# A change to a kernel

A Trainium2 kernel in raw Bass. Each change is traced through the code before it is run; then its result is given, and at the end why.

## The inputs

From the reference program:

~~~python
D_MODEL = 1024
BATCH = 1
SEQ = 256
DEPTH = 2
N_EVEN = (DEPTH + 1) // 2
N_ODD = DEPTH // 2
D_FF = 2816
N_MOD = 9
EPS = 1e-6
ATT_HEADS = 4
ATT_QK_DIM = 64
ATT_V_DIM = 2 * ATT_QK_DIM
QK_COLS = ATT_HEADS * 2 * ATT_QK_DIM
ATT_WIDTH = ATT_HEADS * ATT_V_DIM
Q_BLOCK = 128
POOL_WINDOWS = (2, 4, 8, 16)
POOL_GROUPS = len(POOL_WINDOWS)
POOL_WIDTH = D_MODEL // 2
POOL_GROUP_DIM = POOL_WIDTH // POOL_GROUPS
AB_IN_WIDTH = 2 * QK_COLS + ATT_WIDTH + POOL_WIDTH
MIX_WIDTH = ATT_WIDTH + POOL_WIDTH
CONV_WIDTH = D_MODEL
CONV_K = 3
DEPTH_2 = 1
ROPE_THETA = 500000.0
NORM_EPS = 1e-6
MLA_HEADS = 8
MLA_NOPE = 64
MLA_ROPE = 32
MLA_V = 64
KV_LORA = 4 * MLA_V
Q_LORA = 3 * KV_LORA
ATTN_Q_BLOCK = 128
MOBA_HEADS = 8
MOBA_HD = 64
MOBA_ROT = MOBA_HD // 4
MOBA_BLOCK = 256
MOBA_TOPK = 3
MOBA_Q_CHUNK = 32
N_GROUPS = 4
EXPERTS_PER_GROUP = 8
N_EXPERTS = N_GROUPS * EXPERTS_PER_GROUP
EXPERT_TOPK = 2
EXPERT_FF = 256
EXPERT_BLOCK = 256
IN_WIDTH = sum(IN_SPLITS)
def setup_inputs(seed=0):
    out = dict(first_inputs(seed))
    for name, value in second_inputs(seed + 1).items():
        if name != "x":
            out[name + "_2"] = value
    return out
def setup_inputs(seed=0):
    import zlib
    import numpy as np
    out = dict(_drawn_inputs(seed))
    spreads = {}
    factors = {'qk_norm_g': 3.026,
     'lambda_q1': 8.0,
     'attn_norm_2': 8.0,
     'q_norm_2': 8.0,
     'kv_norm_2': 8.0,
     'ffn_norm_2': 4.344,
     'b_router_group_2': 7.728,
     'b_router_expert_2': 8.0,
     'final_norm_2': 2.805}
    for name, (base, spread) in spreads.items():
        noise = np.random.default_rng([zlib.crc32(name.encode()), seed]).standard_normal(out[name].shape)
        drawn = base * np.exp(spread * noise) if base else spread * noise
        out[name] = jnp.asarray(drawn.astype(out[name].dtype))
    for name, factor in factors.items():
        out[name] = (out[name] * factor).astype(out[name].dtype)
    return out
~~~

## The kernel

This version passes the check below. Parts that the changes do not touch are left out, as marked.

~~~python
from contextlib import ExitStack
import numpy as np
import concourse.bass as bass
from concourse import mybir
F32 = mybir.dt.float32
F32R = mybir.dt.float32r
ALU = mybir.AluOpType
ACT = mybir.ActivationFunctionType
AX_X = mybir.AxisListType.X
P = 128
T = 256
D = 1024
# ... lines 13 to 57 left out
def constants():
    parts, at = [], {}
    def put(name, a):
        a = np.asarray(a, np.float32)
        full = np.zeros((P, a.shape[1]), np.float32)
# ... lines 63 to 69 left out
    moba = np.zeros((P, P))
# ... lines 71 to 75 left out
    mla = np.zeros((P, MLA_ROPE))
# ... lines 77 to 87 left out
    c, s = np.ones((P, T)), np.zeros((P, T))
# ... lines 89 to 94 left out
    c, s = np.ones((P, T)), np.zeros((P, T))
# ... lines 96 to 106 left out
ROWS = {}
# ... lines 108 to 113 left out
def build(nc, a, const_dram, out):
# ... lines 115 to 118 left out
    with ctx:
# ... lines 120 to 126 left out
        def sem(name):
            if name not in sem_of:
                sem_of[name] = ctx.enter_context(nc.semaphore(name))
            return sem_of[name]
# ... lines 131 to 152 left out
        zeros = sb("zeros", [P, P], F32R)
# ... lines 154 to 169 left out
        def col(name, k=0, n=1):
            o, _ = ROWS[name]
# ... lines 172 to 213 left out
        ps = ctx.enter_context(nc.psum_tensor("ps", [P, 8, 512], F32))
# ... lines 215 to 277 left out
        def _(sp):
# ... lines 279 to 298 left out
            o, _ = ROWS["lam"]
# ... lines 300 to 418 left out
        def _(pool):
# ... lines 420 to 425 left out
            pool.memset(zeros[:, :].bitcast(F32), 0.0).then_inc(sem("zeros_ready"), 1)
# ... lines 427 to 432 left out
            for g, w in enumerate((2, 4, 8, 16)):
                h = w // 2
                link(pool.tensor_tensor(dst[:, g:4, 16:PADT], src[:, g:4, 16:PADT], src[:, g:4, 16 - h:PADT - h], ALU.add))
                o, _ = const_at["inv_count"]
# ... lines 437 to 448 left out
        def _(pe):
            wait = Tally(pe)
            freed = {}
            def own(bank):
                if bank in freed:
                    pe.wait_ge(*freed.pop(bank))
# ... lines 455 to 460 left out
                pe.matmul(o, wh, xl, start=False, stop=False, skip_group_check=shared)
                return pe.matmul(o, wl, xh, start=False, stop=stop, skip_group_check=shared)
            turn = [0, 0, 0]
            def slot_ready(s):
                turn[s] += 1
                pe.wait_ge(split[s], turn[s])
            def feature_major(s, outs, nk, m, xh, xl, k0_=0, step=None, ready=None):
                cols = widths[s][turn[s] - 1] // nk
                wh = whi[s][:, 0:nk * cols].rearrange("p (k n) -> p k n", k=nk)
                wl = wlo[s][:, 0:nk * cols].rearrange("p (k n) -> p k n", k=nk)
                for n, o in enumerate(outs):
                    c = slice(n * (step or m), n * (step or m) + m)
                    for j in range(nk):
                        k = j
                        if ready and n == 0:
                            ready(j)
                        mm = three(o, wh[:, k, c], wl[:, k, c], xh[:, k0_ + k, :], xl[:, k0_ + k, :], j == 0, j == nk - 1)
                mm.then_inc(used[s], 1)
            def first_two():
                def product(s, k, m):
                    c = slice(k * 2 * P + m * P, k * 2 * P + (m + 1) * P)
                    return three(ps[:, s, m * T:(m + 1) * T], whi[s][:, c], wlo[s][:, c], hhi[:, k, :], hlo[:, k, :],
                                 k == 0, k == KT - 1)
                for k in range(KT):
                    wait("h_ready")
                    for s in range(2):
                        product(s, k, 0)
                for s in range(2):
                    for k in range(KT):
                        mm = product(s, k, 1)
                    mm.then_inc(used[s], 1)
            def first_units(freed_by):
                for s in range(2):
                    slot_ready(s)
                    own(s)
                first_two()
                for s in range(2):
                    frees(s, freed_by[s])
            def bank_pair(b, m=P):
                return [ps[0:m, b, 0:T], ps[0:m, b, T:2 * T]]
            def one_tile(s, n, o, xh=hhi, xl=hlo):
                for k in range(KT):
                    c = slice(k * 2 * P + n * P, k * 2 * P + (n + 1) * P)
                    mm = three(o, whi[s][:, c], wlo[s][:, c], xh[:, k, :], xl[:, k, :], k == 0, k == KT - 1)
                return mm
            def linear(stage, u, freed_by=None, xh=hhi, xl=hlo, ready=None, b=None):
                s, b = u % 3, u % 2 if b is None else b
                slot_ready(s)
                own(b)
                feature_major(s, bank_pair(b), KT, P, xh, xl, ready=ready)
                if freed_by:
                    frees(b, freed_by)
            def token_major(stage, u, freed_by):
                s, b = u % 3, u % 2
                slot_ready(s)
                own(b)
                wh = whi[s][:, :].rearrange("p (k n) -> p k n", k=KT)
                wl = wlo[s][:, :].rearrange("p (k n) -> p k n", k=KT)
                for t in range(2):
                    tt = slice(t * P, t * P + P)
                    for k in range(KT):
                        o = ps[:, b, t * T:(t + 1) * T]
                        pe.matmul(o, hhi[:, k, tt], wh[:, k, :], start=(k == 0), stop=False)
                        pe.matmul(o, hhi[:, k, tt], wl[:, k, :], start=False, stop=False)
                        mm = pe.matmul(o, hlo[:, k, tt], wh[:, k, :], start=False, stop=(k == KT - 1))
                mm.then_inc(used[s], 1)
                frees(b, freed_by)
            wait("x_landed", 16)
            wait("const_landed", 16)
            for k in range(KT):
                for t in range(2):
                    mm = pe.transpose(ps[:, 2 + k // 2, (k % 2) * T + t * P:(k % 2) * T + (t + 1) * P],
                                      xin[:, t, k * P:(k + 1) * P], ident)
                if k % 2:
                    mm.then_inc(sem("xT_ready"), 1)
            wait("rows_landed", 16 * 17)
            pe.transpose(ps[:, 7, 0:NROWS], vrows[0:NROWS, :], ident[0:NROWS, 0:NROWS])
            for l in range(2):
                mm = pe.transpose(ps[:, 7, P + 72 * l:P + 72 * l + 72], brows[:, l, :], ident[0:72, 0:72])
            mm.then_inc(sem("vcols_ready"), 1)
# ... lines 541 to 547 stand in the diff
                for k in range(KT):
                    if k % 2 == 0:
                        wait("sq_ready")
# ... lines 551 to 556 stand in the diff
                if r == 0:
                    if not isinstance(v_before, int) or v_before > 0:
                        pe.wait_ge(sem("mod_ready"), v_before)
                for kk in range(2):
                    k = 2 * r + kk
                    for j in range(4):
                        mm = pe.matmul(ps[32 * j:32 * j + 32, 6, 0:T], cact[:, k:k + 1].to_broadcast([P, 32]),
                                       ada_raw[:, i, kk * D + j * T:kk * D + (j + 1) * T],
                                       start=(k == 0), stop=(k == KT - 1))
                mm.then_inc(ada_used[i], 1)
            def ada_turn(v):
                pe.wait_ge(sem("adarow_ready"), v + 1)
                for b in range(2):
                    mm = pe.transpose(ps[:, 6, T + b * P:T + (b + 1) * P], adarow[:, b * P:(b + 1) * P], ident)
                mm.then_inc(sem("adacol_ready"), 1)
                if isinstance(v, int):
                    freed[6] = (sem("mod_ready"), v + 1)
            def ada_reduce(v, n):
                pe.wait_ge(ada_used[1], v * 2 + 2)
                pe.wait_ge(sem("mod_ready"), v)
                for j in range(4):
                    mm = pe.matmul(ps[32 * j:32 * j + 32, 6, 0:T], ones[:, 0:32], adasum[:, j * T:(j + 1) * T],
                                   start=True, stop=True)
                mm.then_inc(sem("ada_reduced"), 1)
            def ada_half(v, half):
                for r in (2 * half, 2 * half + 1):
                    ada_quarter(r, 2 * v + half, v)
            def ada_vector(v):
                ada_half(v, 0)
                ada_half(v, 1)
            wait("cact_ready")
            ada_half(0, 0)
            pe.wait_ge(sem("lam_exp"), 1)
            norm_sums()
            ada_half(0, 1)
            ada_turn(0)
            ada_vector(1)
            ada_turn(1)
            def chunked(stage, layer_v=None, nv=5):
                b0, ch, count = first[stage], chunk0[stage], NCH
                def gate(c):
                    pe.wait_ge(split[0], c + b0[0] + 1)
                    if not (isinstance(c, int) and c + ch == 0):
                        pe.wait_ge(sem("silu_done"), c + ch)
                    halves(0, ps[:, 0, :])
                def up(c):
                    pe.wait_ge(split[1], c + b0[1] + 1)
                    if not (isinstance(c, int) and c + ch == 0):
                        pe.wait_ge(sem("hid_done"), c + ch)
                    halves(1, ps[:, 1, :])
                def halves(s, o):
                    wh = whi[s][:, :].rearrange("p (k n) -> p k n", k=KT)
                    wl = wlo[s][:, :].rearrange("p (k n) -> p k n", k=KT)
                    for m in range(2):
                        for k in range(KT):
                            mm = three(o[:, m * T:(m + 1) * T], wh[:, k, m * P:(m + 1) * P], wl[:, k, m * P:(m + 1) * P],
                                       hhi[:, k, :], hlo[:, k, :], k == 0, k == KT - 1)
                    mm.then_inc(used[s], 1)
                def down(c, parity, last=False):
                    if last:
                        wait("last_split")
                    else:
                        pe.wait_ge(split[2], c + b0[2] + 1)
                    pe.wait_ge(sem("hid_split"), c + ch + 1)
                    wh = whi[2][:, :].rearrange("p (k n) -> p k n", k=2)
                    wl = wlo[2][:, :].rearrange("p (k n) -> p k n", k=2)
                    for m in range(KT):
                        if last and m == 4:
                            pe.wait_ge(split[2], c + b0[2] + 1)
                        o = ps[:, 2 + m // 2, (m % 2) * T:(m % 2 + 1) * T]
                        for k in range(2):
                            mm = three(o, wh[:, k, m * P:(m + 1) * P], wl[:, k, m * P:(m + 1) * P],
                                       hidhi[parity][:, k, :], hidlo[parity][:, k, :], False, last and k == 1, shared=True)
                        if last and m in (1, 3, 5):
                            mm.then_inc(sem("out_pair"), 1)
                        if m == 3 and not last:
                            mm.then_inc(sem("down_half"), 1)
                    mm.then_inc(used[2], 1)
                for o in range(16):
                    pe.matmul(ps[:, 2 + o // 4, (o % 4) * P:(o % 4 + 1) * P], zeros[:, :], zeros[:, :], start=True, stop=True)
                pe.wait_ge(split[0], b0[0] + 1)
                if ch:
                    pe.wait_ge(sem("silu_done"), ch)
                pe.wait_ge(split[1], b0[1] + 1)
                if ch:
                    pe.wait_ge(sem("hid_done"), ch)
                first_two()
                def pair(i, v=None):
                    for half in range(2):
                        c = i * 2 + half
                        gate(c + 1)
                        up(c + 1)
                        if v is not None and half:
                            ada_reduce(v, i + weighed[stage])
                        down(c, half)
                    if v is not None:
                        ada_turn(v)
                pairs = (count - 1) // 2
                if layer_v is None:
                    nv = 0
                else:
                    with pe.Fori(0, nv) as i:
                        pair(i, i + layer_v)
                if nv < pairs:
                    with pe.Fori(nv, pairs) as i:
                        pair(i)
                down(count - 1, (count - 1) % 2, last=True)
                for s in range(3):
                    turn[s] = b0[s] + count
            wait("zeros_ready")
            chunked("ffn0", 2)
            def square_sums(weights, i, b, n=2 * T, start=True, stop=True, o=0):
                own(b)
                return pe.matmul(ps[:, b, o:o + n], weights, sq[:, i, 0:n], start=start, stop=stop)
            def qk_sums(i):
                wait("sq_done")
                square_sums(c_("halves"), i % 2, 7).then_inc(sem("stat_ready"), 1)
                frees(7, "stat_read")
            def scores(i, q, k):
                b = 2 + i % 4
                own(b)
                pe.matmul(ps[:, b, 0:P], q[:, 0:P], k[:, 0:P], start=True, stop=True)
                pe.matmul(ps[:, b, P:3 * P], q[:, P:2 * P], k[:, 0:2 * P], start=True, stop=True).then_inc(sem("scores_ready"), 1)
                frees(b, "exp_done")
            def probs_turn(e):
                own(7)
                wait("probs_ready")
                for j in range(3):
                    mm = pe.transpose(ps[:, 7, j * P:(j + 1) * P], exps[:, e, j * P:(j + 1) * P], ident)
                mm.then_inc(sem("turned"), 1)
                frees(7, "probsT_ready")
            def values(i, o, v):
                wait("probsT_ready")
                p = probsT[:, i % 2, :]
                pe.matmul(o, v[0], p[:, 0:T], start=True, stop=False)
                return pe.matmul(o[:, P:T], v[1], p[:, T:3 * P], start=False, stop=True)
            def diff_scores(h):
# ... lines 694 to 700 stand in the diff
                    linear("mix0", u, "sq_done" if u < 4 else "pool_in_ready")
                elif u < 2:
                    pass
                else:
                    token_major("mix0", u, "v_ready")
                if u in (2, 3):
                    ada_half(7, u - 2)
                if u == 4:
                    ada_turn(7)
                if u in (5, 7):
                    ada_half(8, (u - 5) // 2)
                if 1 <= u <= 4:
                    qk_sums(u - 1)
                if u == 6:
                    wait("qk_ready", 4)
                    diff_scores(0)
            wait("v_ready", 2)
            for h in range(5):
                if h < 3:
                    diff_scores(h + 1)
                if h == 0:
                    ada_turn(8)
                if h < 4:
                    probs_turn((2 * h) % 4)
                if h == 4:
                    own(2)
                    wait("o_read")
                    square_sums(ones, 0, 2).then_inc(sem("stat_ready"), 1)
                    frees(2, "stat_read")
                if h:
                    g = h - 1
                    if g % 2 == 0:
                        own(6)
                    mm = values(g, ps[:, 6, (g % 2) * T:(g % 2 + 1) * T], [v0[:, t, g * P:(g + 1) * P] for t in range(2)])
                    if g % 2:
                        mm.then_inc(sem("o_ready"), 1)
                        frees(6, "o_read")
                if h == 3:
                    wait("pooled")
                    wait("small_landed", 16 * 8)
                    for j in range(2):
                        own(j)
                        for g in range(2):
                            mm = pe.matmul(ps[:, j, g * T:(g + 1) * T], poolw[:, 2 * j + g, :], pool_d[:, 2 * j + g, :], start=True, stop=True)
                        mm.then_inc(sem("pool_out"), 1)
                        frees(j, "pool_read")
            def open_bank(b):
                own(b)
                for o in range(4):
                    pe.matmul(ps[:, b, o * P:(o + 1) * P], zeros[:, :], zeros[:, :], start=True, stop=True)
            def output_part(s, b, k, xh, xl, last=False):
                for m in range(2):
                    c = slice(k * 2 * P + m * P, k * 2 * P + (m + 1) * P)
                    mm = three(ps[:, b, m * T:(m + 1) * T], whi[s][:, c], wlo[s][:, c], xh[:, k, :], xl[:, k, :],
                               False, last, shared=True)
                if last:
                    mm.then_inc(used[s], 1)
            for s, b in ((2, 0), (0, 1)):
                open_bank(b)
                slot_ready(s)
                for k in range(4, 8):
                    if b == 0 and k % 2 == 0:
                        wait("mix_split")
                    output_part(s, b, k, mhi, mlo)
                if b == 0:
                    own(3)
                    wait("o_read")
                    square_sums(ones, 1, 3).then_inc(sem("stat_ready"), 1)
                    frees(3, "stat_read")
            for s, b in ((2, 0), (0, 1)):
                for k in range(4):
                    if b == 0 and k % 2 == 0:
                        wait("mix_split")
                    output_part(s, b, k, mhi, mlo, last=(k == 3))
                frees(b, "x_ready")
            for u in (10, 11):
                linear("mix0", u, "x_ready", mhi, mlo)
# ... lines 778 to 795 stand in the diff
                wait("rope_in")
                if r == 0:
                    mm = pe.matmul(ps[64:96, b, 0:T], c_("swap_mla", slice(64, 96)), krope[64:96, :], start=True, stop=True)
                elif r < 5:
                    src = q0[:, 2 * (r - 1):2 * r, :] if r < 3 else k0[:, 2 * (r - 3):2 * (r - 2), :]
                    mm = pe.matmul(ps[:, b, :], c_("swap_moba"), src, start=True, stop=True)
                else:
                    mm = pe.matmul(ps[64:96, b, :], c_("swap_mla", slice(64, 96)), qA[64:96, 2 * (r - 5):2 * (r - 4), :],
                                   start=True, stop=True)
                mm.then_inc(sem("rope_swapped"), 1)
                frees(b, "rope_read")
            def latent_sums(j):
                wait("sq_done")
                b = 7 if j < 3 else 6
                if j in (0, 3):
                    own(b)
                for n in range(2):
                    mm = pe.matmul(ps[:, b, 0:T], ones, sq[:, j % 2, n * T:(n + 1) * T],
                                   start=(j in (0, 3) and n == 0), stop=(j >= 2 and n == 1))
                mm.then_inc(sem("sums_done"), 1)
                if j >= 2:
                    frees(b, "stat_read")
            first_units(("sq_done", "sq_done"))
            for u in range(4):
                if u > 1:
                    linear("blk2", u, "sq_done")
                if u:
                    latent_sums(u - 1)
            slot_ready(1)
            own(0)
            feature_major(1, [ps[0:MLA_Q, 0, 0:T]], KT, MLA_Q, hhi, hlo)
            frees(0, "rope_in")
            latent_sums(3)
            linear("blk2", 5, "rope_in")
            rope(0)
            for u in range(6, 9):
                linear("blk2", u, "rope_in")
                rope(u - 5)
            token_major("blk2", 9, "v_ready")
            rope(4)
            token_major("blk2", 10, "v_ready")
            slot_ready(2)
            wait("latent_split", 2)
            wh = whi[2][:, :].rearrange("p (k h n) -> p k h n", k=2, h=MLA_H)
            wl = wlo[2][:, :].rearrange("p (k h n) -> p k h n", k=2, h=MLA_H)
            for h in range(MLA_H):
                for k in range(2):
                    three(ps[:, 2 + h // 2, (h % 2) * T:(h % 2 + 1) * T], wh[:, k, h, :], wl[:, k, h, :],
                          mhi[:, 6 + k, :], mlo[:, 6 + k, :], k == 0, k == 1)
            for t in range(2):
                own(t)
                tt = slice(t * P, t * P + P)
                for k in range(2):
                    pe.matmul(ps[:, t, :], mhi[:, 6 + k, tt], wh[:, k, :, 64:], start=(k == 0), stop=False)
                    pe.matmul(ps[:, t, :], mhi[:, 6 + k, tt], wl[:, k, :, 64:], start=False, stop=False)
                    mm = pe.matmul(ps[:, t, :], mlo[:, 6 + k, tt], wh[:, k, :, 64:], start=False, stop=(k == 1))
                frees(t, "ukv_v_read")
            mm.then_inc(used[2], 1)
            for u in UQ_UNITS:
                s, b = u % 3, u % 2
                slot_ready(s)
                own(b)
                feature_major(s, bank_pair(b, MLA_Q), QL // P, MLA_Q, mhi, mlo)
                frees(b, "rope_in")
                if u > UQ_UNITS[0]:
                    rope(5 + u - UQ_UNITS[0] - 1)
            rope(8)
            wait("ukv_k_read", 1)
            wait("v_ready", 2)
            wait("roped", 5)
            def head(i):
                if i < MOBA_H:
                    r = slice(64 * (i % 2), 64 * (i % 2) + 64)
                    scores(i, q0[r, i // 2, :], k0[r, i // 2, :])
                else:
                    if i == MOBA_H:
                        wait("roped", 4)
                    scores(i, qA[0:MLA_Q, i - 8, :], kA[0:MLA_Q, i - 8, :])
            head(0)
            head(1)
            for i in range(17):
                if i + 2 < 16:
                    head(i + 2)
                if i < 16:
                    u, n = 16 + i // 2, i % 2
                    if n == 0:
                        slot_ready(u % 3)
                        own(u % 2)
# ... lines 884 to 888 left out
                if i:
                    h = i - 1
                    if h % 2 == 0:
                        own(6)
# ... lines 893 to 899 left out
            for j in range(2):
                for which in range(2):
# ... lines 902 to 905 left out
                    own(b)
                    own(b + 1)
# ... lines 908 to 923 left out
            norm_sums()
            own(7)
            pe.matmul(ps[0:NG + NE, 7, 0:T], brout[:, :], ones[0:1, 0:1].to_broadcast([1, T]), start=True, stop=False)
# ... lines 927 to 1056 left out
            norm_sums()
# ... lines 1058 to 1064 left out
        def _(act):
# ... lines 1066 to 1092 left out
                act.activation(root[:, o:o + n], ps[:, b, 0:n], ACT.Sqrt, bias=eps[:, 0:1], scale=1.0 / width).then_inc(sem("stat_read"), 1)
# ... lines 1094 to 1265 left out
                    act.activation(root[:, 0:T], ps[:, 7, 0:T], ACT.Sqrt, bias=eps, scale=1.0 / QL).then_inc(sem("stat_read"), 1)
                if u == 5:
                    wait("sums_done")
                    act.activation(root[:, T:2 * T], ps[:, 6, 0:T], ACT.Sqrt, bias=eps, scale=1.0 / KVL).then_inc(sem("stat_read"), 1)
# ... lines 1270 to 1388 left out
        def _(dve):
# ... lines 1390 to 1445 left out
            def ada_mod(v):
# ... lines 1447 to 1449 left out
                dve.tensor_tensor(modv[:, sl].rearrange("p (j b) -> p j b", j=4), src,
                                  bada[:, sl].rearrange("p (j b) -> p j b", j=4), ALU.add).then_inc(sem("mod_ready"), 1)
# ... lines 1452 to 1461 left out
            def norm(gain, shift, scale=None, final=False, vectors=0, inverted=False, slot=None):
                if scale is not None:
                    dve.wait_ge(sem("mod_ready"), vectors)
# ... lines 1465 to 1487 left out
            norm(ng(0, 0), mod(0, 0), mod(0, 1), vectors=2, inverted=True)
# ... lines 1489 to 1547 left out
            def add_output(stage, scale=None, half=False, vectors=0):
                if half:
                    dve.wait_ge(sem("mod_ready"), vectors)
# ... lines 1551 to 1580 left out
            add_output("ffn0", mod(0, 2), half=True, vectors=3)
            norm(ng(0, 1), mod(0, 3), mod(0, 4), vectors=5)
# ... lines 1583 to 1594 left out
            def negative_max(i):
# ... lines 1596 to 1598 left out
                link(dve.tensor_tensor(diag, diag, causal.rearrange("p (o n) -> p o n", o=1).to_broadcast([P, 2, P]), ALU.add))
# ... lines 1600 to 1642 left out
            norm(ng(0, 2), mod(0, 6), mod(0, 7), vectors=8)
            refill(2)
            chunked("ffn1", 9)
            add_output("ffn1", mod(0, 8), half=True, vectors=9)
            norm(ng(1, 0), mod(1, 0), mod(1, 1), vectors=11)
            refill(2)
            chunked("ffn2", 14, 4)
            add_output("ffn2", mod(1, 2), half=True, vectors=12)
            norm(ng(1, 1), mod(1, 3), mod(1, 4), vectors=18)
# ... lines 1652 to 1677 left out
            norm(ng(1, 2), mod(1, 6), mod(1, 7), vectors=18, slot=0)
            chunked("ffn3")
            add_output("ffn3", mod(1, 8), half=True, vectors=18)
# ... lines 1681 to 1683 left out
            def both(t, rows):
                return t[rows, :].rearrange("p (o t) -> p o t", o=1).to_broadcast([rows.stop - rows.start, 2, T])
            def rope(r):
# ... lines 1687 to 1690 left out
                if r == 0:
# ... lines 1692 to 1696 left out
                    dve.tensor_copy(kA[rows, :, :], krope[rows, :].rearrange("p (o t) -> p o t", o=1).to_broadcast([32, MLA_H, T])).then_inc(sem("roped"), 1)
# ... lines 1698 to 1796 left out
            def spread(x, n):
                return x.to_broadcast([P, 2, n])
            def first_best(x, best, cand, hot, n):
                link(dve.tensor_reduce(best, x, AX_X, ALU.max))
                link(dve.tensor_tensor(cand, x, spread(best, n), ALU.is_equal))
                link(dve.tensor_tensor(cand, cand, rank[:, 8 - n:8].rearrange("p (o n) -> p o n", o=1).to_broadcast([P, 2, n]), ALU.mult))
# ... lines 1803 to 1932 left out
def kernel(**inputs):
# ... lines 1934 to 1941 left out
    table, _ = constants()
# ... lines 1943 to 1948 left out
~~~

## The check

Each version is built for the chip and then run in the instruction-level simulator with its race detector on. The run must end, and the outputs must be finite and agree with the reference within bounds. A version can fail by a data race, a semaphore race, a deadlock, NaN or inf, wrong values, a read of memory that it has not written, or a refusal by the build. The simulator fills memory that was never written with NaN and refuses most reads of bytes that still belong to an earlier tile.

## Change 1, to the kernel above

~~~diff
--- before.py
+++ after.py
@@ -541,7 +541,14 @@
             wait("lam_prod")
             pe.matmul(ps[:, 7, 400:402], ones, lam[:, 0:2], start=True, stop=True).then_inc(sem("lam_sum"), 1)
             norms = [0]
-            def norm_sums():
+            def keep_clock(n, vectors):
+                if n:
+                    own(6)
+                    pe.wait_ge(sem("mod_ready"), vectors)
+                for _ in range(n):
+                    pe.matmul(ps[:, 6, T:2 * T], zeros[:, :], zeros[:, :].rearrange("p (o n) -> p o n", o=1).to_broadcast([P, 2, P]),
+                              start=True, stop=True)
+            def norm_sums(fill=0, vectors=0):
                 norms[0] += 1
                 counts["x_ready"] = 4 * norms[0]
                 own(7)
@@ -551,6 +558,7 @@
                     mm = pe.matmul(ps[:, 7, 0:T], ones, hf[:, k, :], start=(k == 0), stop=(k == KT - 1))
                 mm.then_inc(sem("stat_ready"), 1)
                 frees(7, "stat_read")
+                keep_clock(fill, vectors)
             def ada_quarter(r, n, v_before=None):
                 i = r % 2
                 pe.wait_ge(ada_landed[i], (n + 1) * 16)
@@ -694,7 +702,7 @@
                 for half in range(2):
                     rows = slice(64 * half, 64 * half + 64)
                     scores(2 * h + half, q0[rows, h, :], k0[rows, h, :])
-            norm_sums()
+            norm_sums(30, 7)
             first_units(("sq_done", "sq_done"))
             for u in range(8):
                 if 1 < u < 6:
@@ -778,18 +786,18 @@
             def outputs(stage, u0, ready=None):
                 for j in range(4):
                     linear(stage, u0 + j, "x_ready", mhi, mlo, ready if j == 0 else None)
-            norm_sums()
+            norm_sums(18, 9)
             chunked("ffn1", 9)
-            norm_sums()
+            norm_sums(18, 14)
             chunked("ffn2", 14, 4)
-            norm_sums()
+            norm_sums(30, 18)
             first_units(("evacuated", "v_done"))
             for u in range(2, 12):
                 linear("mix1", u, ("evacuated", "v_done", "y_done")[u % 3])
             outputs("mix1", 12, lambda k: wait("mix_split") if k % 2 == 0 else None)
-            norm_sums()
+            norm_sums(18, 18)
             chunked("ffn3")
-            norm_sums()
+            norm_sums(30, 18)
             def rope(r):
                 b = (7, 6)[r % 2]
                 own(b)
~~~

### Trace

1. The diff, hunk by hunk.
 - Hunk 1 adds `keep_clock(n, vectors)`. It calls `own(6)`, waits on `mod_ready` and issues n matmuls of `zeros` by `zeros` into `ps[:, 6, T:2 * T]`. `norm_sums` gains `fill=0, vectors=0`.
 - Hunk 2 calls `keep_clock(fill, vectors)` after `frees(7, "stat_read")`.
 - Hunk 3: the norm before mix0 passes (30, 7).
 - Hunk 4: before ffn1 (18, 9), before ffn2 (18, 14), before mix1 (30, 18), before ffn3 (18, 18), before blk2 (30, 18). No buffer or semaphore is added.

2. Operand legality. Stationary is `zeros[:, :]`, [128, 128] F32R. Moving is `zeros` viewed as [128, 1, 128] and broadcast to [128, 2, 128], 256 columns. The output is 256 fp32 columns, T to 2T of bank 6, bytes 1024 to 2047 of a 2 KiB bank. The opening of `chunked` already multiplies `zeros` by `zeros`. A 3-D moving operand against a flat output already occurs in `rope` (`ps[:, b, :]` with `src` [P, 2, T]), and a step-0 operand occurs in `ada_quarter`. Dim 0 stays the partition dim. The shapes agree: 2 × 128 = 256.

3. Who writes `zeros`? `pool.memset(zeros[:, :].bitcast(F32), 0.0).then_inc(sem("zeros_ready"), 1)`. The PE runs `wait("zeros_ready")` before `chunked("ffn0", 2)`, and the first nonzero fill comes after that. The first `norm_sums()`, between `ada_half(0, 0)` and `ada_half(0, 1)`, keeps fill 0. That matters: vector 0's group is half done in bank 6 columns 0:T there, and a start there would clear its bits. With n = 0 the `if n` and the empty loop emit nothing. The two later `norm_sums()` calls after blk2 are also empty.

4. Does a start=True fill clear a live group in bank 6? The Trainium skill's PSUM page says such a start clears the written bits of the whole bank in the quadrants written. Up to `latent_sums(3)` the accumulating users are `ada_quarter` (k from 0 to 7), `values` and `latent_sums(3)`.
 - Fill (30, 7): ffn0 has 2816 / 256 = 11 chunks, so 5 pairs with nv = 5, vectors 2 to 6. Each `ada_reduce` is start and stop at once. Vector 7's quarters start at u = 2, after the fill.
 - Fill (18, 9): vector 8 turned at h = 0, and `values` for g = 3 closed at h = 4.
 - Fills 14 and 18: only whole `ada_reduce` groups precede them.
 - Before blk2: `latent_sums(3)` comes later and starts with start=True.
 No group is open at any fill.

5. Readers of bank 6 before fill (30, 7). Columns 0:T feed the row copy, and `ada_turn` waits `adarow_ready` for v + 1 before transposing. Columns T:2T are read by `ada_mod`, whose `tensor_tensor` carries `.then_inc(sem("mod_ready"), 1)`. Inside the loop `ada_turn` gets a register, so `freed[6]` still holds (mod_ready, 2) from `ada_turn(1)`. `own(6)` therefore waits only for 2. Is the read for vector 6 uncovered? The next line, `pe.wait_ge(sem("mod_ready"), vectors)` with 7, closes it: vectors 0 to 6 give seven increments. A bank conflict with DVE is ruled out.

6. Fill (18, 9). At h = 4, `frees(6, "o_read")` records the read of g = 2 and 3. `own(6)` pops it, so the output read precedes the fill. Vectors 0 to 8 give 9. The wait cannot be the first to need vector 8: `ada_turn(8)` set `freed[6]` to (mod_ready, 9), which `own(6)` at h = 1 already met.

7. Fill (18, 14). ffn1 runs vectors 9 to 13. The last `ada_turn(13)` leads to mod_ready 14. `freed[6]` is empty, so `own(6)` emits nothing and the explicit wait carries the order. Fill (30, 18): ffn2 runs 14 to 17, giving 18. No vector follows, so 18 is also the final value for the last two fills.

8. Can these waits hang? PE sends `stat_ready` before `keep_clock`, so DVE's norm never waits on the fill for its statistics. For 7: PE had issued `ada_turn(6)` in the fifth pair, and DVE needs only that. The DVE loop bodies are left out, but each `ada_reduce(v)` waits mod_ready v, so DVE handles the vectors pair by pair. DVE's `norm(ng(1, 1), ..., vectors=18)` itself needs 18 before continuing, so the fourth fill's value is reached in its own stream earlier. For 14, `ada_reduce(14)` in ffn2 already waits the same value. A placement of the `ada_mod(6)` or `ada_mod(13)` call beyond the norm would matter, but no printed line suggests one. The waits are satisfied by work already issued.

9. Accesses after each fill. Next in bank 6: `ada_quarter(0, 14, 7)` with start at k = 0; `ada_reduce(9)` in ffn1; `ada_reduce(14)` in ffn2; nothing in mix1 on printed lines; `rope(1)` and `latent_sums(3)` in blk2. All are PE writes. The Trainium skill's PSUM page says matmuls start and complete in program order, so the fill lands first. Readers of columns T:2T wait on `adacol_ready` or `rope_swapped`, incremented by later PE matmuls.

10. Does removing an entry from `freed` lose a wait later? A popped wait has been executed by the PE itself, so later bank 6 writes on that engine still follow it. `ada_turn(7)` sets a fresh entry afterwards, as before. `own(7)` and `frees(7, "stat_read")` are unchanged, and the `x_ready` count is untouched.

11. Before ffn3: mix1 uses `linear` with banks u % 2, and the printed part of mix1 shows no bank 6 user. Before blk2: `chunked("ffn3")` uses banks 0 to 5 and passes no vectors. Bank 6 has no foreign reader at either point.

12. Semaphore race: `mod_ready` is raised by DVE alone, one per vector, so a value names one increment. The new waits of 7, 9, 14 and 18 add no increments and clear nothing.

13. Values: the fill results are zero and are never read before being overwritten with start=True matmuls or transposes.

14. Forecast. The riskiest new access is the first fill's write of bank 6 while DVE may still read vector 6's columns; `pe.wait_ge(sem("mod_ready"), vectors)` with 7 closes it. What remains is the unseen place of DVE's `ada_mod` calls. A pass is expected.

Verdict before the run: it passes the check (chance of passing: 94 in 100).

### Result

The version passed the check. It also gave the right result on a Trainium2 chip.

## Why change 1 passed

A near version failed with a data race:

~~~text
PsumBankConflict: PSUM bank conflict (core 0): Activation READ(ps) and the earlier PE WRITE(ps) both use PSUM bank 7, partitions 0-31, and nothing orders them: the earlier instruction is PE instruction #1753 and engine Activation is only synchronized with PE instructions through #1734.
Prior Instruction I-1498 :  PE Matmult out=[dt.float32@ps_set+3840:[[4096, 128], [1, 256]]] in=[dt.float32r@zeros_set:[[128, 128], [0, 2], [1, 128]], dt.float32r@zeros_set:[[128, 128], [1, 128]]] start_tensor_calc=True stop_tensor_calc=True tile_size=(128, 128) tile_position=(0, 0) 
[cut]
~~~

From that version to this one:

~~~diff
--- before.py
+++ after.py
@@ -542,9 +542,12 @@
             pe.matmul(ps[:, 7, 400:402], ones, lam[:, 0:2], start=True, stop=True).then_inc(sem("lam_sum"), 1)
             norms = [0]
-            def keep_clock(n):
+            def keep_clock(n, vectors):
+                if n:
+                    own(6)
+                    pe.wait_ge(sem("mod_ready"), vectors)
                 for _ in range(n):
-                    pe.matmul(ps[:, 7, T:2 * T], zeros[:, :], zeros[:, :].rearrange("p (o n) -> p o n", o=1).to_broadcast([P, 2, P]),
+                    pe.matmul(ps[:, 6, T:2 * T], zeros[:, :], zeros[:, :].rearrange("p (o n) -> p o n", o=1).to_broadcast([P, 2, P]),
                               start=True, stop=True)
-            def norm_sums(fill=0):
+            def norm_sums(fill=0, vectors=0):
                 norms[0] += 1
                 counts["x_ready"] = 4 * norms[0]
@@ -556,5 +559,5 @@
                 mm.then_inc(sem("stat_ready"), 1)
                 frees(7, "stat_read")
-                keep_clock(fill)
+                keep_clock(fill, vectors)
             def ada_quarter(r, n, v_before=None):
                 i = r % 2
@@ -700,5 +703,5 @@
                     rows = slice(64 * half, 64 * half + 64)
                     scores(2 * h + half, q0[rows, h, :], k0[rows, h, :])
-            norm_sums(30)
+            norm_sums(30, 7)
             first_units(("sq_done", "sq_done"))
             for u in range(8):
@@ -784,16 +787,16 @@
                 for j in range(4):
                     linear(stage, u0 + j, "x_ready", mhi, mlo, ready if j == 0 else None)
-            norm_sums(18)
+            norm_sums(18, 9)
             chunked("ffn1", 9)
-            norm_sums(18)
+            norm_sums(18, 14)
             chunked("ffn2", 14, 4)
-            norm_sums(30)
+            norm_sums(30, 18)
             first_units(("evacuated", "v_done"))
             for u in range(2, 12):
                 linear("mix1", u, ("evacuated", "v_done", "y_done")[u % 3])
             outputs("mix1", 12, lambda k: wait("mix_split") if k % 2 == 0 else None)
-            norm_sums(18)
+            norm_sums(18, 18)
             chunked("ffn3")
-            norm_sums(30)
+            norm_sums(30, 18)
             def rope(r):
                 b = (7, 6)[r % 2]
~~~

The added matmuls run on the PE straight after `stat_ready`, while the norm's statistics are being read, so they must write a bank that nobody is then reading. Bank 6 meets this once its last reader is done. Before the first fill `freed[6]` still holds (mod_ready, 2), because `ada_turn` sets it only for an integer v. `pe.wait_ge(sem("mod_ready"), vectors)` with 7 covers DVE's read of vector 6. Before the second fill `own(6)` takes the `o_read` entry, and 14 and 18 cover the later vectors. No accumulation group is open in bank 6 at any nonzero fill.

The near version wrote `ps[:, 7, T:2 * T]`. The message's offset 3840 is 7 * 512 + 256. Activation was synchronized with the PE only through #1734, likely the matmul carrying `stat_ready`, and read bank 7 while PE #1753 was unordered with it. Its likely read is the square root, whose `stat_read` increment no fill waited for. Disjoint columns do not help: the message and the Trainium skill's PSUM page both judge a conflict by bank and quadrant. Moving the fills to bank 6 removes that conflict. A bank 6 version without the `mod_ready` wait was not run.

The trace in hindsight. Step 5 finds that `own(6)` asks only for 2 and that the wait for 7 covers vector 6; step 7 does the same for 14 and 18, while step 6 rightly finds that `own(6)` at h = 1 had already met 9. Step 9 is false where it says "Readers of columns T:2T wait on `adacol_ready` or `rope_swapped`": `values` for odd g also fills those columns and raises `o_ready`, again a later PE matmul, so the order holds. The trace never asks what Activation reads in bank 7 just after `stat_ready`. Steps 5 and 8 rest on left-out lines for the row copy and the place of the `ada_mod` calls; the passing run settles the doubt about a hang.

To carry over. When filler matmuls are put behind a PE increment that releases a reader, check that their PSUM bank differs from the one being read, and that explicit waits cover the chosen bank's last readers where a register-indexed loop left the ownership record stale.
